# A change to a kernel

A Trainium2 kernel in raw Bass. Each change is traced through the code before it is run; then its result is given, and at the end why.

## The inputs

From the reference program:

~~~python
D_MODEL = 1024
BATCH = 1
SEQ = 256
DEPTH = 2
HEAD_DIM = 64
BRANCH_WIDTH = 256
N_HEADS_A = 4
IDX_HEADS = 4
IDX_DIM = 32
TOPK_MAX = 256
N_GROUPS_B = 4
GROUP_DIM_B = 64
CHUNK = 128
N_HEADS_C = 4
CONV_WIDTH = 3
Q_BLOCK = 128
ROPE_THETA = 10000.0
N_BRANCH = 4
N_EXPERT_GROUPS = 4
EXPERTS_PER_GROUP = 8
N_EXPERTS = N_EXPERT_GROUPS * EXPERTS_PER_GROUP
TOPK_IN_GROUP = 2
D_EXPERT = 256
MOE_BLOCK = 128
EPS = 1e-6
SPLIT_SIZES = (BRANCH_WIDTH, BRANCH_WIDTH, BRANCH_WIDTH,
               IDX_HEADS * IDX_DIM, IDX_DIM, IDX_HEADS,
               BRANCH_WIDTH, BRANCH_WIDTH,
               BRANCH_WIDTH, BRANCH_WIDTH, BRANCH_WIDTH,
               BRANCH_WIDTH, BRANCH_WIDTH, BRANCH_WIDTH,
               N_BRANCH * D_MODEL)
W_IN_COLS = sum(SPLIT_SIZES)
kernel_name = 'hybrid_gated_mixer_hmoe'
_drawn_inputs = setup_inputs
def setup_inputs(seed: int = 0) -> dict:
    key = jax.random.key(seed)
    ks = jax.random.split(key, 19)
    def nrm(k, shape, fan):
        return jax.random.normal(k, shape, jnp.float32) * fan ** -0.5
    def noise(k, shape, s):
        return jax.random.normal(k, shape, jnp.float32) * s
    return {
        'x': jax.random.normal(ks[0], (BATCH, SEQ, D_MODEL), jnp.float32),
        'positions': jnp.broadcast_to(jnp.arange(SEQ, dtype=jnp.int32), (BATCH, SEQ)),
        'norm1_g': 1.0 + noise(ks[1], (DEPTH, D_MODEL), 0.02),
        'w_in': nrm(ks[2], (DEPTH, D_MODEL, W_IN_COLS), D_MODEL),
        'sgu_ln_g': 1.0 + noise(ks[3], (DEPTH, BRANCH_WIDTH), 0.02),
        'sgu_ln_b': noise(ks[4], (DEPTH, BRANCH_WIDTH), 0.02),
        'w_spatial': nrm(ks[5], (DEPTH, N_GROUPS_B, CHUNK, CHUNK), CHUNK),
        'b_spatial': 1.0 + noise(ks[6], (DEPTH, N_GROUPS_B, CHUNK), 0.1),
        'conv_w': nrm(ks[7], (DEPTH, CONV_WIDTH, BRANCH_WIDTH), CONV_WIDTH),
        'w_branch': nrm(ks[8], (DEPTH, N_BRANCH, BRANCH_WIDTH, D_MODEL), BRANCH_WIDTH),
        'w_out': nrm(ks[9], (DEPTH, D_MODEL, D_MODEL), D_MODEL),
        'norm2_g': 1.0 + noise(ks[10], (DEPTH, D_MODEL), 0.02),
        'w_router_group': nrm(ks[11], (DEPTH, D_MODEL, N_EXPERT_GROUPS), D_MODEL),
        'b_router_group': noise(ks[12], (DEPTH, N_EXPERT_GROUPS), 0.01),
        'w_router_expert': nrm(ks[13], (DEPTH, D_MODEL, N_EXPERTS), D_MODEL),
        'b_router_expert': noise(ks[14], (DEPTH, N_EXPERTS), 0.01),
        'w_exp_gate': nrm(ks[15], (DEPTH, N_EXPERTS, D_MODEL, D_EXPERT), D_MODEL),
        'w_exp_up': nrm(ks[16], (DEPTH, N_EXPERTS, D_MODEL, D_EXPERT), D_MODEL),
        'w_exp_down': nrm(ks[17], (DEPTH, N_EXPERTS, D_EXPERT, D_MODEL), D_EXPERT),
        'norm_f_g': 1.0 + noise(ks[18], (D_MODEL,), 0.02),
    }
def setup_inputs(seed=0):
    import zlib
    import numpy as np
    out = dict(_drawn_inputs(seed))
    spreads = {}
    factors = {'sgu_ln_g': 3.628, 'sgu_ln_b': 3.573, 'b_router_group': 4.051, 'norm_f_g': 2.908}
    for name, (base, spread) in spreads.items():
        noise = np.random.default_rng([zlib.crc32(name.encode()), seed]).standard_normal(out[name].shape)
        drawn = base * np.exp(spread * noise) if base else spread * noise
        out[name] = __import__('jax').numpy.asarray(drawn.astype(out[name].dtype))
    for name, factor in factors.items():
        out[name] = (out[name] * factor).astype(out[name].dtype)
    return out
~~~

## The kernel

This version passes the check below. Parts that the changes do not touch are left out, as marked.

~~~python
import math
from contextlib import ExitStack
import numpy as np
import concourse.bass as bass
from concourse import mybir
F32 = mybir.dt.float32
F32R = mybir.dt.float32r
I32 = mybir.dt.int32
ACT = mybir.ActivationFunctionType
ALU = mybir.AluOpType
AX = mybir.AxisListType
D = 1024
T = 256
DEPTH = 2
P = 128
TT = T // P
C = D // P
# ... lines 18 to 22 left out
NE, NG, EG = 32, 4, 8
# ... lines 24 to 51 left out
GE = 4
GROUPS = NE // GE
SLOTS = 32
MAXPASS = T // SLOTS
# ... lines 56 to 70 left out
PG2, PBS, PCW, PBR = 0, C, C + 4, C + 10
NSMALL = PBR + NG + NE
PER_LAYER = dict(
    hi_done=2 * NU, lo_done=2 * NU, half_used=2 * NU, xn_act=1, xn_dve=1, tr_out=3, diag_ok=1, ir_mm=1, xT_mm=13, xT_hi=10, xT_lo=12,
    first=1, ws_T=1, ws_ready=1, block_out=22, rot_i=2, rot_a=2, idx_T=1, idx_out=1, rel_mm=2, rel_out=2,
    qk_T=1, qk_out=1, zc_mm=2, zc_out=2, zabs=4, zln=2, zarg=2, zexp=2, pT_mm=4, pT_out=4, pv_mm=4, y_out=4,
    conv_y=1, ln_var=1, ln_root=1, vn_dve=1, vn_done=1, sgu_mm=1, yb_done=1, yT_mm=3, yT_hi_out=4, yT_lo_out=4,
# ... lines 78 to 84 stand in the diff
          w_out, norm2_g, w_rg, b_rg, w_re, b_re, w_eg, w_eu, w_ed, norm_f_g, out):
    ctx = ExitStack()
    with ctx:
        def sb(name, shape, dt=F32):
            return ctx.enter_context(nc.sbuf_tensor(name, shape, dt))
# ... lines 90 to 98 left out
        hT_hi = over("hT_hi", [P, C, T], LATE + 4 * UNIT)
        hT_lo = over("hT_lo", [P, C, T], LATE + 5 * UNIT)
        yT_hi = over("yT_hi", [P, 2, 2, T], LATE + 6 * UNIT)
        yT_lo = over("yT_lo", [P, 2, 2, T], LATE + 6 * UNIT + HALF)
        hT = late[:, 4 * UNIT:5 * UNIT].rearrange("p (c t) -> p c t", c=C)
        x = sb("x", [P, TT, D])
        wide = sb("wide", [P, TT, D])
# ... lines 106 to 116 left out
        wr = sb("wr", [P, C, NG + NE])
# ... lines 118 to 125 left out
        slot_no = sb("slot_no", [P, SLOTS])
        slot_cur = sb("slot_cur", [P, SLOTS])
        slots_on = sb("slots_on", [P, SLOTS])
# ... lines 129 to 132 left out
        g_rows = sb("g_rows", [2 * DEPTH * C, P])
        gT = sb("gT", [P, 2 * DEPTH * C])
# ... lines 135 to 149 left out
        bdT = wide[:, 0, 0:512].rearrange("p (m t) -> p m t", m=2)
        ikT = wide[:, 0, 512:768]
# ... lines 152 to 154 left out
        merged = wide
        vn = idx
        diag = mb[:, 0:T].rearrange("p (t s) -> p t s", t=TT)
        pick = idx[:, :, 0:P]
        wpick = idx[:, :, P:2 * P]
        hG = [b_.rearrange("p (c s) -> p c s", c=C) for b_ in
# ... lines 161 to 164 left out
        hid = brf[0:SLOTS, 512:1024].rearrange("p (a f) -> p a f", a=2)
# ... lines 166 to 172 left out
        ps = ctx.enter_context(nc.psum_tensor("ps", [P, 8, 512], F32))
        def sem(name):
            return ctx.enter_context(nc.semaphore(name))
        st_loaded = [sem(f"st_loaded{i}") for i in range(MRING)]
        gu_loaded = [sem(f"gu_loaded{i}") for i in range(RP)]
        d_loaded = [sem(f"d_loaded{i}") for i in range(RD)]
        x_loaded1 = sem("x_loaded1")
        x_loaded, pos_loaded, g1_loaded, once_loaded = (sem("x_loaded"), sem("pos_loaded"), sem("g1_loaded"),
                                                        sem("once_loaded"))
        layer_loaded, gain_loaded = sem("layer_loaded"), sem("gain_loaded")
        out_stored, x_out = sem("out_stored"), sem("x_out")
        out_act, out_dve, gained = sem("out_act"), sem("out_dve"), sem("gained")
        tab, dve_c, pool_c = sem("tab"), sem("dve_c"), sem("pool_c")
        squares, root, inv_rms = sem("squares"), sem("root"), sem("inv_rms")
        hi_done, lo_done, half_used, xn_act, xn_dve = (
            sem("hi_done"), sem("lo_done"), sem("half_used"), sem("xn_act"), sem("xn_dve"))
        tr_out, diag_ok, ir_mm, gain_mm, gain_out = (
            sem("tr_out"), sem("diag_ok"), sem("ir_mm"), sem("gain_mm"), sem("gain_out"))
        xT_mm, xT_hi, xT_lo, first, ws_T = (
            sem("xT_mm"), sem("xT_hi"), sem("xT_lo"), sem("first"), sem("ws_T"))
        ws_ready, block_out, rot_i, rot_a, idx_T = (
            sem("ws_ready"), sem("block_out"), sem("rot_i"), sem("rot_a"), sem("idx_T"))
        idx_out, rel_mm, rel_out, qk_T, qk_out = (
            sem("idx_out"), sem("rel_mm"), sem("rel_out"), sem("qk_T"), sem("qk_out"))
        zc_mm, zc_out, zabs, zln, zarg = (
            sem("zc_mm"), sem("zc_out"), sem("zabs"), sem("zln"), sem("zarg"))
        zexp, pT_mm, pT_out, pv_mm, y_out = (
            sem("zexp"), sem("pT_mm"), sem("pT_out"), sem("pv_mm"), sem("y_out"))
        conv_y, ln_var, ln_root, vn_dve, vn_done = (
            sem("conv_y"), sem("ln_var"), sem("ln_root"), sem("vn_dve"), sem("vn_done"))
        sgu_mm, yb_done, yT_mm, yT_hi_out, yT_lo_out = (
            sem("sgu_mm"), sem("yb_done"), sem("yT_mm"), sem("yT_hi_out"), sem("yT_lo_out"))
        la_mm, la_max, la_exp, gate_prod, gate_sum = (
            sem("la_mm"), sem("la_max"), sem("la_exp"), sem("gate_prod"), sem("gate_sum"))
# ... lines 207 to 213 stand in the diff
        scat_T, scatT_out, gu_mm, silu_out = (
            sem("scat_T"), sem("scatT_out"), sem("gu_mm"), sem("silu_out"))
        hid_out, hid_T, hidT_out, down_mm = (
            sem("hid_out"), sem("hid_T"), sem("hidT_out"), sem("down_mm"))
        y_act, y_dve, scat_mm, x_add = sem("y_act"), sem("y_dve"), sem("scat_mm"), sem("x_add")
        x_slot, x_diff, x_pick, x_wpick, x_gath, x_hG = (
            sem("x_slot"), sem("x_diff"), sem("x_pick"), sem("x_wpick"), sem("x_gath"), sem("x_hG"))
        x_wT, x_scatT, x_load, x_gu, x_silu, x_hid = (
            sem("x_wT"), sem("x_scatT"), sem("x_load"), sem("x_gu"), sem("x_silu"), sem("x_hid"))
        x_end = sem("x_end")
        x_hT, x_hidT, x_dn, x_y, x_sc, x_sum = (
            sem("x_hT"), sem("x_hidT"), sem("x_dn"), sem("x_y"), sem("x_sc"), sem("x_sum"))
        def layer_count(layer):
            return lambda s_, v: (s_, PER_LAYER[s_.name] * layer + v)
        w_in_v = w_in.rearrange("l (c p) n -> l p c n", c=C)
        w_br_v = w_branch.rearrange("l b (k p) n -> l b p k n", p=P)
        w_out_v = w_out.rearrange("l (c p) n -> l p c n", p=P)
        w_eg_v = w_eg.rearrange("l e (p c) f -> (l e) p c f", c=C)
        w_eu_v = w_eu.rearrange("l e (p c) f -> (l e) p c f", c=C)
# ... lines 233 to 249 left out
        def load_mixer_unit(sp, u, l):
            kind = MIXER_UNITS[u]
            s = stage(u, l)
            if kind[0] == "in":
                _, c0, n, h = kind
                dst = slot(s).rearrange("p (k n) -> p k n", k=4)[:, :, 0:n]
                src = w_in_v[l][:, 4 * h:4 * h + 4, c0:c0 + n]
            elif kind[0] == "branch":
                dst = slot(s).rearrange("p (k n) -> p k n", k=2)
                src = w_br_v[l][kind[1]]
            else:
                dst = slot(s).rearrange("p (k n) -> p k n", k=2)
                src = w_out_v[l][:, 2 * kind[1]:2 * kind[1] + 2, :]
            sp.dma_start(dst, src).then_inc(st_loaded[s], 16)
# ... lines 264 to 281 left out
        def load_gate_up(sp, e, l):
            w = pair_slot(e, l)
            for part, src in enumerate((w_eg_v, w_eu_v)):
                sp.dma_start(w[:, part * UNIT:(part + 1) * UNIT].rearrange("p (c f) -> p c f", c=C),
# ... lines 286 to 303 left out
        def square_of_x(t):
            nc.scalar.activation(wide[:, t, :], x[:, t, :], ACT.Square, accum_out=ss[:, t:t + 1]).then_inc(squares, 1)
# ... lines 306 to 321 left out
        def g1_col(l, c):
            return gT[:, C * l + c:C * l + c + 1]
        def g2_col(l, c):
            return gT[:, C * (DEPTH + l) + c:C * (DEPTH + l) + c + 1]
        def keep_warm(k, bank_no):
            for _ in range(k):
                nc.tensor.matmul(ps[:, bank_no, 0:P], ones[:], ident[:], start=True, stop=True,
                                 skip_group_check=True)
        xp = [x[:, t, :].rearrange("p (q c) -> p c q", c=C) for t in range(TT)]
        xnp = [wide[:, t, :].rearrange("p (c q) -> p c q", c=C) for t in range(TT)]
        def bank(b, n=1):
            return ps[:, b, :] if n == 1 else ps[:, b:b + n, :]
        with nc.Block() as whole:
            @whole.tensor
            def _(pe):
                pe.wait_ge(pool_c, 2)
                keep_warm(13, 3)
# ... lines 339 to 342 left out
                for l in range(DEPTH):
                    L = layer_count(l)
                    mm = nc.tensor.matmul
# ... lines 346 to 349 left out
                    def three(dst, st, mv, start, stop):
                        mm(dst, st[0], mv[0], start=start, stop=False, skip_group_check=True)
                        mm(dst, st[0], mv[1], start=False, stop=False, skip_group_check=True)
                        return mm(dst, st[1], mv[0], start=False, stop=stop, skip_group_check=True)
# ... lines 354 to 363 left out
                    def in_half(v, use, layout):
# ... lines 365 to 369 left out
                        begin, end = chunks[0][0] == 0, chunks[-1][0] == C - 1
# ... lines 371 to 377 left out
                        elif layout == "transposed":
# ... lines 379 to 390 left out
                        if v < 4:
                            for c, k in chunks:
                                pe.wait_ge(*L(xT_lo, XT_GROUP_OF[c] + 1))
                                for dst, st, mv, opens in outs:
# ... lines 395 to 405 left out
                    def wide_unit(u, use, st, first_, last_):
                        for v in (2 * u, 2 * u + 1):
# ... lines 408 to 412 left out
                            for n, (hf, t) in enumerate(order):
# ... lines 414 to 419 left out
                                elif first_ and last_ and v % 2 == 1 and n == 1:
# ... lines 421 to 430 left out
                    def logits(qk, t, b0, done):
                        w = P * (t + 1)
                        for m in range(2):
                            for r in range(2):
                                ins = mm(ps[:, b0 + r, 256 * m:256 * m + w],
                                         qk[HD * r:HD * r + HD, m, P * t:P * t + P],
                                         qk[HD * r:HD * r + HD, 2 + m, 0:w], start=(m == 0), stop=True,
                                         skip_group_check=True)
# ... lines 439 to 445 left out
                    def pv(v, t, b0):
                        for s_, h in enumerate((0, 2, 1, 3)):
                            for b in range(t + 1):
                                ins = mm(ps[:, b0, HD * h:HD * h + HD], pT[:, b, s_, :],
                                         v[:, b, HD * h:HD * h + HD], start=(b == 0), stop=(b == t),
                                         skip_group_check=True)
# ... lines 452 to 459 left out
                    if l == 0:
                        pe.wait_ge(x_loaded, 16)
                        x_transposes(0, 0, C)
                        pe.wait_ge(g1_loaded, 32)
                        nc.tensor.transpose(ps[:, 2, 0:2 * DEPTH * C], g_rows[:], ident[0:2 * DEPTH * C, 0:2 * DEPTH * C])\
                            .then_inc(gain_mm, 1)
                        pe.wait_ge(x_loaded1, 16)
                        x_transposes(1, 0, C)
                    else:
                        for k in range(4):
                            pe.wait_ge(*layer_count(l - 1)(x_add, 4 * GROUPS - 3 + k))
                            x_transposes(k // 2, C // 2 * (k % 2), C // 2 * (k % 2) + C // 2)
# ... lines 472 to 479 left out
                    for t in range(TT):
                        ins = mm(ps[:, 6, P * t:P * t + P], ones[:], diag[:, t, :], start=(t == 0), stop=True,
                                 skip_group_check=True)
# ... lines 483 to 490 left out
                    for t, b0 in ((0, 4), (1, 6)):
                        w = P * (t + 1)
                        for h in range(IH):
                            dst = ps[:, 4, P * h:P * h + P] if t == 0 else ps[:, 6 + h // 2,
                                                                             T * (h % 2):T * (h % 2) + T]
                            ins = mm(dst, iqT[:, h, P * t:P * t + P], ikT[:, 0:w], start=True, stop=True,
                                     skip_group_check=True)
# ... lines 498 to 526 left out
                    for g in range(NG):
                        ins = mm(ps[:, 6, P * g:P * g + P], wsT[:, g, :], vn[:, :, HD * g:HD * g + HD],
                                 start=(g == 0), stop=True, skip_group_check=True)
# ... lines 530 to 585 left out
                    wide_unit(32, 22, m_tile(0), True, False)
                    pe.wait_ge(*L(gate_sum, 6))
                    m_transposes(4)
                    wide_unit(33, 22, m_tile(1), False, False)
                    pe.wait_ge(*L(xT_lo, 9))
# ... lines 591 to 597 stand in the diff
                            ins = nc.tensor.transpose(ps[:, 4 + 2 * t + c // 4, P * (c % 4):P * (c % 4) + P],
                                                      x[:, t, P * c:P * c + P], ident[:])
                            if c % 4 == 3:
                                ins.then_inc(xT_mm, 1)
                    for t in range(TT):
                        for c in range(C):
                            if c % 4 == 0:
                                pe.wait_ge(*(L(xT_lo, 10), L(xT_lo, 11), L(xT_lo, 12), L(xT_hi, 10))[2 * t + c // 4])
# ... lines 606 to 612 stand in the diff
                    mm(ps[:, 2, 32:96], ones[:], m0.broadcast_to([P, 2, NE]), start=False, stop=False,
                       skip_group_check=True)
# ... lines 615 to 627 stand in the diff
                    def gate_up(w, hg, i, b, done, second_half=None):
                        w = w.rearrange("p (s c f) -> p s c f", s=2, c=C)
                        for c in range(C):
                            if c == C // 2 and second_half is not None:
                                pe.wait_ge(*second_half)
                            for j in range(4):
                                ins = mm(ps[32 * j:32 * j + 32, b, 0:P], hg[:, c, SLOTS * i:SLOTS * i + SLOTS],
                                         w[:, :, c, 64 * j:64 * j + 64], start=(c == 0), stop=(c == C - 1))
                        ins.then_inc(done, 1)
                    def hid_transposes(par, done):
                        for k in range(2):
                            ins = nc.tensor.transpose(ps[:, 4, SLOTS * k:SLOTS * k + SLOTS], hid[:, par, k::2],
                                                      ident[0:SLOTS, 0:SLOTS])
                        ins.then_inc(done, 1)
                    def down(w, par, b, done):
                        w = w.rearrange("p (k d) -> p k d", k=2)
                        for k in range(2):
                            for q in range(4):
                                ins = mm(ps[32 * q:32 * q + 32, b, 0:256], hidT[:, par, k, :],
                                         w[:, k, 256 * q:256 * q + 256], start=(k == 0), stop=(k == 1))
                        ins.then_inc(done, 1)
                    def wpick_transposes(done):
                        for t in range(TT):
                            ins = nc.tensor.transpose(ps[:, 7, P * t:P * t + P], wpick[:, t, :], ident[:])
# ... lines 652 to 669 stand in the diff
                        if e >= 2:
                            pe.wait_ge(*L(y_act, e - 1))
                            pe.wait_ge(*L(y_dve, e - 1))
                        down(down_slot(e, l), e % 2, 5 + e % 2, down_mm)
                    def scatter_group(g, banks, in_turn):
                        pe.wait_ge(*L(scatT_out, g + 1))
                        pe.wait_ge(*L(y_act, GE * g + GE))
                        pe.wait_ge(*L(y_dve, GE * g + GE))
                        if g >= 1:
                            pe.wait_ge(*L(x_add, 4 * g))
                        for k in range(4):
                            t, hf = k // 2, k % 2
                            if k == 1 and g + 2 < GROUPS:
                                pe.wait_ge(*L(gath_out, 2 * (g + 2) + 1))
                            if k >= 2 and in_turn:
                                pe.wait_ge(*L(x_add, 4 * g + k - 1))
                            mm(bank(banks[k]), scatT[:, t, :], y_slots[g % 2][:, 512 * hf:512 * hf + 512],
                               start=True, stop=True).then_inc(scat_mm, 1)
                    def hid_expert(e):
                        pe.wait_ge(*L(hid_out, e + 1))
# ... lines 690 to 697 stand in the diff
                        g, i = e // GE, e % GE
                        if i == 0 and g + 1 < GROUPS:
                            gather_group(g + 1)
                        if i == 1 and g >= 1:
                            scatter_group(g - 1, (7, 0, 7, 0), True)
                        if i == 2:
                            pe.wait_ge(*L(wpick_ok, g + 1))
                            if g >= 1:
                                pe.wait_ge(*L(x_add, 4 * g - 1))
                            wpick_transposes(scat_T)
                        if e + 2 < NE:
                            gate_up_expert(e + 2)
                        if e + 1 < NE:
                            hid_expert(e + 1)
                        if e + 2 >= NE:
                            keep_warm(4, 1)
                        down_expert(e)
                        if e == NE // 2:
                            pe.wait_ge(*L(passes_ok, 1))
                            most = pe.value_load(npass[0:1, 0:1], min_val=1, max_val=MAXPASS)
                    keep_warm(4, 1)
                    scatter_group(GROUPS - 1, (7, 0, 1, 2), False)
# ... lines 720 to 725 left out
                def extra_pass():
                    n = pe.snap(extra)
                    pe.wait_ge(x_pick, n + 1)
                    gather(0, x_gath)
# ... lines 730 to 732 left out
                    for i in range(GE):
                        pe.wait_ge(x_load, 192 * n + 48 * (i + 1))
                        gate_up(x_pair, hG[0], i, 2, x_gu)
                        pe.wait_ge(x_hid, 4 * n + i + 1)
                        for k in range(2):
                            ins = mm(ps[:, 4, SLOTS * k:SLOTS * k + SLOTS], hid[:, 0, k::2],
                                     ident[0:SLOTS, 0:SLOTS], start=True, stop=True)
# ... lines 740 to 746 left out
                    for k in range(4):
                        t, hf = k // 2, k % 2
                        ins = mm(bank((7, 0, 1, 4)[k]), scatT[:, t, :], y_slots[0][:, 512 * hf:512 * hf + 512],
# ... lines 750 to 752 left out
                for l in range(DEPTH):
                    most, fork = passes[l]
                    nc.switch_bb(f"pe_more_{l}", parent=fork)
                    with pe.Fori(1, most):
                        with pe.Fori(0, GROUPS):
                            extra_pass()
                    pe.wait_ge(x_sum, pe.snap(extra))
                    keep_warm(1, 3)
# ... lines 761 to 763 left out
            def _(sp):
# ... lines 765 to 771 left out
                for l in range(DEPTH):
# ... lines 773 to 776 left out
                    for kind, e in FIRST_LOADS[l]:
# ... lines 778 to 780 left out
                        elif name == "yT":
                            sp.wait_ge(*L(half_used, 2 * NU - 4))
                        elif name in ("split", "lo0", "lo1", "hT1"):
                            sp.wait_ge(*L(half_used, 2 * NU))
                        elif name == "hT0":
# ... lines 786 to 807 left out
                    sp.wait_ge(*L(passes_ok, 1))
                    most = sp.value_load(npass[0:1, 0:1], min_val=1, max_val=MAXPASS)
                    def extra_pass(g):
                        n = sp.snap(extra)
                        for i in range(GE):
                            sp.wait_ge(x_dn, 4 * n + i + 1)
                            for part, src in enumerate((w_eg_v, w_eu_v)):
                                sp.dma_start(x_pair[:, part * UNIT:(part + 1) * UNIT]
                                             .rearrange("p (c f) -> p c f", c=C),
                                             src[l * NE + g * GE + i]).then_inc(x_load, 16)
                            sp.dma_start(x_down.rearrange("p (k d) -> p k d", k=2), w_ed_v[l * NE + g * GE + i])\
                                .then_inc(x_load, 16)
                        sp.reg_add(extra, extra, 1)
                    with sp.If(most > 1):
                        sp.wait_ge(*L(gu_mm, NE))
                        sp.wait_ge(*L(down_mm, NE))
                        with sp.Fori(1, most):
                            with sp.Fori(0, GROUPS) as g:
                                extra_pass(g)
                sp.wait_ge(*L(gu_mm, max(e for e in range(NE) if PAIRS[DEPTH - 1][e % RP] == 0) + 1))
                sp.dma_start(gain, norm_f_g.rearrange("(o n) -> o n", o=1).broadcast_to([P, D]))\
                    .then_inc(gain_loaded, 16)
                sp.wait_ge(out_dve, 1)
                sp.dma_start(out[0][P:2 * P, :], wide[:, 1, :]).then_inc(out_stored, 16)
                sp.wait_ge(out_stored, 16 * TT)
            @whole.scalar
            def _(act):
                act.dma_start(pos_i[:], positions[0].rearrange("(t p) -> p t", p=P),
                              allow_slow_non_contiguous=True).then_inc(pos_loaded, 16)
                for k, src in enumerate((norm1_g, norm2_g)):
                    act.dma_start(g_rows[DEPTH * C * k:DEPTH * C * (k + 1), :],
# ... lines 839 to 844 left out
                nc.scalar.activation(gT[:], ps[:, 2, 0:2 * DEPTH * C], ACT.Copy).then_inc(gain_out, 1)
                for l in range(DEPTH):
                    L = layer_count(l)
                    A = nc.scalar.activation
                    small = small_all[:, l, :]
# ... lines 850 to 855 left out
                    def block_evac(k, dst, b0, func=ACT.Copy, n=512):
# ... lines 857 to 860 left out
                        A(dst, ps[:, b0:b0 + 2, 0:n], func).then_inc(block_out, 1)
# ... lines 862 to 865 left out
                    def token_evac(k, dst, b0, func=ACT.Copy, n=512):
                        act.wait_ge(*L(half_used, 2 * LAST_UNIT[k] + 2))
                        for t in range(TT):
                            ins = A(dst[:, t, :], ps[:, b0 + t, 0:n], func, scale=ir[:, t:t + 1])
# ... lines 870 to 934 left out
                    A(qkT_c[:, 0:2, :], bank(0), ACT.Copy).then_inc(block_out, 1)
# ... lines 936 to 951 left out
                    A(cxT[:, 0:2, :], bank(0), ACT.Copy).then_inc(block_out, 1)
# ... lines 953 to 1014 left out
                    def mT_high(k, dst, b0):
                        for b in range(2):
                            act.wait_ge(*L(xT_mm, k + b + 2))
                            A(dst(b), ps[:, b0 + b, :], ACT.Copy).then_inc(xT_hi, 1)
# ... lines 1019 to 1037 left out
                    A(xnp[0], xp[0], ACT.Copy, scale=ir[:, 0:1]).then_inc(xn_act, 1)
# ... lines 1039 to 1045 left out
                    def hidT_of(e):
                        act.wait_ge(*L(hid_T, e + 1))
                        A(hidT[:, e % 2, :, :], ps[:, 4, 0:2 * SLOTS], ACT.Copy).then_inc(hidT_out, 1)
# ... lines 1049 to 1051 left out
                    for e in range(NE):
                        g, i = e // GE, e % GE
                        if i == 2:
                            act.wait_ge(*L(scat_T, g + 1))
                            A(scatT, ps[:, 7, 0:2 * P], ACT.Copy).then_inc(scatT_out, 1)
# ... lines 1057 to 1065 left out
                        if e == NE // 2:
                            act.wait_ge(*L(passes_ok, 1))
                            most = act.value_load(npass[0:1, 0:1], min_val=1, max_val=MAXPASS)
                    def extra_pass():
# ... lines 1070 to 1072 left out
                        for i in range(GE):
# ... lines 1074 to 1076 left out
                            A(hidT[:, 0, :, :], ps[:, 4, 0:2 * SLOTS], ACT.Copy).then_inc(x_hidT, 1)
# ... lines 1078 to 1089 left out
                for t in range(TT):
                    act.wait_ge(*layer_count(DEPTH - 1)(x_add, 4 * (GROUPS - 1) + 2 * t + 2))
# ... lines 1092 to 1095 left out
                nc.scalar.activation(wide[:, 0, :], xg[:, 0, :], ACT.Copy, scale=ir[:, 0:1]).then_inc(out_act, 1)
                act.wait_ge(out_act, 1)
                act.dma_start(out[0][0:P, :], wide[:, 0, :]).then_inc(out_stored, 16)
            @whole.gpsimd
            def _(pool):
# ... lines 1101 to 1131 left out
                def layer_load(layer):
                    for k, src in enumerate((sgu_ln_g, sgu_ln_b)):
                        pool.dma_start(lnp[:, k, :], src[layer].rearrange("(o n) -> o n", o=1)
                                       .broadcast_to([P, BW])).then_inc(layer_loaded, 16)
# ... lines 1136 to 1155 left out
                for l in range(DEPTH):
# ... lines 1157 to 1217 left out
                    nc.gpsimd.tensor_tensor(slot_cur[:], slot_no[:], ones[:, 0:SLOTS], ALU.mult).then_inc(x_slot, 1)
# ... lines 1219 to 1223 left out
                    pool.wait_ge(*L(passes_ok, 1))
                    for g in range(GROUPS):
                        pool.wait_ge(*L(pick_ok, g + 1))
                        if g >= 1:
                            pool.wait_ge(*L(scat_T, g))
# ... lines 1229 to 1231 left out
                        ins.then_inc(wpick_ok, 1)
# ... lines 1233 to 1250 left out
                    with pool.If(most > 1):
                        pool.wait_ge(*L(x_add, 4 * GROUPS))
# ... lines 1253 to 1259 left out
            def _(dve):
# ... lines 1261 to 1298 left out
                for l in range(DEPTH):
                    L = layer_count(l)
                    small = small_all[:, l, :]
# ... lines 1302 to 1343 left out
                    def select_mask(t):
                        dst = score_of[t]
                        link(V.tensor_scalar(dst, dst, TAKEN / 1.5, MASKED, ALU.is_gt, ALU.mult))
                        link(V.tensor_tensor(dst, dst, mask_a[:, P:] if t == 0 else mask_a[:], ALU.add))
                    def stick_logits(t, b0):
# ... lines 1349 to 1353 left out
                        V.scalar_tensor_tensor(zc[:, :, 0:w],
# ... lines 1355 to 1357 left out
                                               .broadcast_to([P, NH, w]), ALU.mult, ALU.add).then_inc(zc_out, 1)
# ... lines 1359 to 1450 left out
                    def gate(j, use):
                        hf = j % 2
                        dve.wait_ge(*L(block_out, use + 1))
                        dst = merged[:, :, 512 * hf:512 * hf + 512] if j < 2 else sig[:]
                        V.tensor_tensor(dst, sig[:], br[:, hf, :, :], ALU.mult).then_inc(gate_prod, 1)
                    def mT_low(k, dst, hi_part, b0):
                        for b in range(2):
                            dve.wait_ge(*L(xT_hi, k + b + 2))
                            V.tensor_tensor(dst(b), ps[:, b0 + b, :].rearrange("p (k t) -> p k t", k=2),
# ... lines 1460 to 1480 left out
                    V.tensor_tensor(wsT[:], bank(4).rearrange("p (g t) -> p g t", g=NG),
                                    incl_T[:].rearrange("p (o t) -> p o t", o=1).broadcast_to([P, NG, P]),
                                    ALU.mult).then_inc(ws_ready, 1)
                    lo(6)
                    scaled_evac(2, qkT_c[:, 2:4, :], bank(1))
# ... lines 1486 to 1489 left out
                    scaled_evac(3, bdT, bank(3))
# ... lines 1491 to 1497 left out
                    scaled_evac(4, cxT[:, 2:4, :], bank(1))
# ... lines 1499 to 1559 left out
                    for t in range(TT):
                        dve.wait_ge(*(L(mid_mm, 1), L(half_used, 2 * NU))[t])
                        for hf in range(2):
                            xs = x[:, t, 512 * hf:512 * hf + 512]
                            ins = V.tensor_tensor(xs, xs, bank(2 * hf + t), ALU.add)
# ... lines 1565 to 1567 left out
                    for k in range(3):
                        t, c0 = k // 2, 4 * (k % 2)
                        g2_part = gT[:, C * (DEPTH + l) + c0:C * (DEPTH + l) + c0 + 4]\
                            .rearrange("p (c o) -> p c o", o=1).broadcast_to([P, 4, P])
                        dve.wait_ge(*L(xT_mm, 9 + k + 1))
                        V.tensor_tensor(hT[:, c0:c0 + 4, P * t:P * t + P],
                                        bank(4 + k).rearrange("p (c s) -> p c s", c=4),
# ... lines 1575 to 1577 left out
                    V.tensor_scalar(xnp[1], xp[1], ir[:, 1:2], None, ALU.mult).then_inc(xn_dve, 1)
                    dve.wait_ge(once_loaded, 16 * SMALL_LOADS)
                    for t in range(TT):
                        dve.wait_ge(*L(route_mm, t + 1))
                        ins = V.scalar_tensor_tensor(rl[:, t, :], ps[:, t, 0:NG + NE], ir[:, t:t + 1],
                                                     small[:, PBR:PBR + NG + NE], ALU.mult, ALU.add)
# ... lines 1584 to 1588 left out
                    def bc(ap, w):
                        return ap.rearrange("p (t o) -> p t o", o=1).broadcast_to([P, TT, w])
# ... lines 1591 to 1599 left out
                    sel = r3(40, NG).rearrange("p t (g o) -> p t g o", o=1).broadcast_to([P, TT, NG, EG])
# ... lines 1601 to 1607 left out
                    V.tensor_tensor(r3(64, EG), ing, ranked[:, :, 0:1].broadcast_to([P, TT, EG]), ALU.subtract)\
# ... lines 1609 to 1615 left out
                    both4 = both.rearrange("p t (o e) -> p t o e", o=1).broadcast_to([P, TT, NG, EG])
                    V.tensor_tensor(m4, sel, both4, ALU.mult).then_inc(member_ok, 1)
                    def pick_group(g):
                        if g >= 1:
                            dve.wait_ge(*L(gath_mm, 2 * g))
                            dve.wait_ge(*L(wpick_ok, g))
                        V.tensor_tensor(pick.rearrange("p t (i s) -> p t i s", i=GE),
                                        rankm[:, :, GE * g:GE * g + GE].rearrange("p t (i o) -> p t i o", o=1)
                                        .broadcast_to([P, TT, GE, SLOTS]),
                                        slot_no[:].rearrange("p (o a s) -> p o a s", o=1, a=1)
                                        .broadcast_to([P, TT, GE, SLOTS]), ALU.is_equal).then_inc(pick_ok, 1)
# ... lines 1627 to 1634 left out
                    link(V.tensor_tensor(part, r3(16, EG), both, ALU.mult))
                    link(V.tensor_reduce(sum_e, part, AX.X, ALU.add))
                    link(V.tensor_tensor(sum_e, sum_e, sum_g, ALU.mult))
                    link(V.reciprocal(sum_e, sum_e))
                    link(V.tensor_tensor(part, part, bc(sum_e, EG), ALU.mult))
# ... lines 1640 to 1658 stand in the diff
                                                  ps[32 * j:32 * j + 32, b, 64:128], ALU.mult)
                        return ins
                    def hidden_expert(e):
                        dve.wait_ge(*L(silu_out, e + 1))
                        hidden(e % 2, 2 + e % 2).then_inc(hid_out, 1)
                    def add_group(g, banks):
                        for k in range(4):
                            t, hf = k // 2, k % 2
# ... lines 1667 to 1675 stand in the diff
                        if i == 0 and g + 1 < GROUPS:
                            gather_out(g + 1)
                        if i == 1 and g >= 1:
                            add_group(g - 1, (7, 0, 7, 0))
                        if i == GE - 1 and g + 2 < GROUPS:
                            pick_group(g + 2)
                        if e + 2 < NE:
                            hidden_expert(e + 2)
                        dve.wait_ge(*L(down_mm, e + 1))
                        for q in (2, 3):
                            ins = V.tensor_copy(y_slots[g % 2][SLOTS * i:SLOTS * i + SLOTS, 256 * q:256 * q + 256],
                                                ps[32 * q:32 * q + 32, 5 + e % 2, 0:256])
                        ins.then_inc(y_dve, 1)
                        if e == NE // 2:
                            dve.wait_ge(*L(passes_ok, 1))
                            most = dve.value_load(npass[0:1, 0:1], min_val=1, max_val=MAXPASS)
                    add_group(GROUPS - 1, (7, 0, 1, 2))
                    def extra_pass():
                        n = dve.snap(extra)
                        dve.wait_ge(x_diff, n + 1)
                        V.tensor_scalar(pick, pick, 0.0, None, ALU.is_equal).then_inc(x_pick, 1)
                        dve.wait_ge(x_gath, n + 1)
                        for b in range(2):
                            ins = gather_evac(hG[0], b)
                        ins.then_inc(x_hG, 1)
                        for i in range(GE):
# ... lines 1702 to 1704 left out
                            for q in range(4):
                                ins = V.tensor_copy(y_slots[0][SLOTS * i:SLOTS * i + SLOTS, 256 * q:256 * q + 256],
# ... lines 1707 to 1709 left out
                        for k in range(4):
                            t, hf = k // 2, k % 2
                            xs = x[:, t, 512 * hf:512 * hf + 512]
                            ins = V.tensor_tensor(xs, xs, bank((7, 0, 1, 4)[k]), ALU.add)
                        ins.then_inc(x_sum, 1)
                        dve.reg_add(extra, extra, 1)
                    with dve.If(most > 1):
                        with dve.Fori(1, most):
                            with dve.Fori(0, GROUPS):
# ... lines 1719 to 1723 left out
                for t in range(TT):
                    dve.wait_ge(*layer_count(DEPTH - 1)(x_add, 4 * (GROUPS - 1) + 2 * t + 2))
# ... lines 1726 to 1729 left out
                V.tensor_scalar(wide[:, 1, :], xg[:, 1, :], ir[:, 1:2], None, ALU.mult).then_inc(out_dve, 1)
# ... lines 1731 to 1748 left out
~~~

## The check

Each version is built for the chip and then run in the instruction-level simulator with its race detector on. The run must end, and the outputs must be finite and agree with the reference within bounds. A version can fail by a data race, a semaphore race, a deadlock, NaN or inf, wrong values, a read of memory that it has not written, or a refusal by the build. The simulator fills memory that was never written with NaN and refuses most reads of bytes that still belong to an earlier tile.

## Change 1, to the kernel above

~~~diff
--- before.py
+++ after.py
@@ -78,7 +78,7 @@
     la_mm=2, la_max=2, la_exp=2, gate_prod=8, gate_sum=6, mid_mm=1, wide_mm=4, x_mid=2,
     route_mm=2, gmax=1, gexp=1, emax=1, eexp=1, member_ok=1,
     rank_mm=1, passes_ok=1,
-    pick_ok=GROUPS, wpick_ok=GROUPS, gath_mm=2 * GROUPS, gath_out=2 * GROUPS, scat_T=GROUPS, scatT_out=GROUPS,
+    lead_mm=1, lead_out=1, pick_ok=GROUPS, wpick_ok=GROUPS, gath_mm=2 * GROUPS, gath_out=2 * GROUPS, scat_T=GROUPS, scatT_out=GROUPS,
     gu_mm=NE, silu_out=NE, hid_out=NE, hid_T=NE, hidT_out=NE, down_mm=NE, y_act=NE, y_dve=NE,
     scat_mm=4 * GROUPS, x_add=4 * GROUPS)
 def build(nc, x_in, positions, norm1_g, w_in, sgu_ln_g, sgu_ln_b, w_spatial, b_spatial, conv_w, w_branch,
@@ -207,7 +207,7 @@
         mid_mm, x_mid, route_mm, gmax = sem("mid_mm"), sem("x_mid"), sem("route_mm"), sem("gmax")
         gexp, emax, eexp, member_ok, rank_mm = (
             sem("gexp"), sem("emax"), sem("eexp"), sem("member_ok"), sem("rank_mm"))
-        passes_ok = sem("passes_ok")
+        passes_ok, lead_mm, lead_out = sem("passes_ok"), sem("lead_mm"), sem("lead_out")
         wide_mm = sem("wide_mm")
         pick_ok, wpick_ok, gath_mm, gath_out = (
             sem("pick_ok"), sem("wpick_ok"), sem("gath_mm"), sem("gath_out"))
@@ -591,7 +591,6 @@
                     wide_unit(34, 22, m_tile(2), False, False)
                     wide_unit(35, 22, m_tile(3), False, True)
                     pe.wait_ge(layer_loaded, 16 * 5 * (l + 1))
-                    keep_warm(4, 7)
                     for t in range(TT):
                         pe.wait_ge(*L(x_mid, t + 1))
                         for c in range(C):
@@ -606,7 +605,7 @@
                             ins = mm(ps[:, t, 0:NG + NE], hT[:, c, P * t:P * t + P], wr[:, c, :],
                                      start=(c == 0), stop=(c == C - 1), skip_group_check=True)
                         ins.then_inc(route_mm, 1)
-                    keep_warm(11, 7)
+                    keep_warm(8, 7)
                     pe.wait_ge(*L(member_ok, 1))
                     m0, m1 = member[:, 0:1, :], member[:, 1:2, :]
                     mm(ps[:, 2, 0:64], incl_T[:], member[:], start=True, stop=False, skip_group_check=True)
@@ -615,13 +614,13 @@
                     mm(ps[:, 2, 64:96], ones[:], m1, start=False, stop=True, skip_group_check=True)\
                         .then_inc(rank_mm, 1)
                     keep_warm(5, 7)
-                    def gather(g, dst_done):
+                    def gather(g, dst_done, s0=0):
                         for b in range(2):
                             for c in range(4):
                                 cc = 4 * b + c
                                 for t in range(TT):
-                                    ins = mm(ps[:, b, P * c:P * c + P], wide[:, t, P * cc:P * cc + P],
-                                             pick[:, t, :], start=(t == 0), stop=(t == TT - 1),
+                                    ins = mm(ps[:, b, P * c + s0:P * c + P], wide[:, t, P * cc:P * cc + P],
+                                             pick[:, t, s0:], start=(t == 0), stop=(t == TT - 1),
                                              skip_group_check=True)
                             if dst_done is gath_mm or b == 1:
                                 ins.then_inc(dst_done, 1)
@@ -652,18 +651,27 @@
                         ins.then_inc(done, 1)
                     def gather_group(g):
                         pe.wait_ge(*L(pick_ok, g + 1))
-                        if g == 0:
-                            pe.wait_ge(*L(xn_act, 1))
-                            pe.wait_ge(*L(xn_dve, 1))
                         if g >= 3:
                             pe.wait_ge(*L(x_add, 4 * (g - 2)))
-                        gather(g, gath_mm)
+                        gather(g, gath_mm, SLOTS if g == 0 else 0)
+                    def gather_lead():
+                        pe.wait_ge(*L(pick_ok, 1))
+                        pe.wait_ge(*L(xn_act, 1))
+                        pe.wait_ge(*L(xn_dve, 1))
+                        for c in range(C):
+                            for t in range(TT):
+                                ins = mm(ps[:, 4, SLOTS * c:SLOTS * c + SLOTS], wide[:, t, P * c:P * c + P],
+                                         pick[:, t, 0:SLOTS], start=(t == 0), stop=(t == TT - 1), skip_group_check=True)
+                        ins.then_inc(lead_mm, 1)
                     def gate_up_expert(e):
                         pe.wait_ge(*gu_loads(e, l))
-                        if e % GE == 0:
+                        first_of = 1 if e < GE else 0
+                        if e == 0:
+                            pe.wait_ge(*L(lead_out, 1))
+                        elif e % GE == first_of:
                             pe.wait_ge(*L(gath_out, 2 * (e // GE) + 1))
                         gate_up(pair_slot(e, l), hG[e // GE % 2], e % GE, 2 + e % 2, gu_mm,
-                                L(gath_out, 2 * (e // GE) + 2) if e % GE == 0 else None)
+                                L(gath_out, 2 * (e // GE) + 2) if e and e % GE == first_of else None)
                     def down_expert(e):
                         pe.wait_ge(*d_loads(e, l))
                         pe.wait_ge(*L(hidT_out, e + 1))
@@ -690,8 +698,9 @@
                         if e >= 1:
                             pe.wait_ge(*L(hidT_out, e))
                         hid_transposes(e % 2, hid_T)
+                    gather_lead()
+                    gate_up_expert(0)
                     gather_group(0)
-                    gate_up_expert(0)
                     gate_up_expert(1)
                     hid_expert(0)
                     for e in range(NE):
@@ -1640,19 +1649,24 @@
                     V.tensor_tensor(wt[:].rearrange("p t (g e) -> p t g e", g=NG), sel,
                                     part.rearrange("p t (o e) -> p t o e", o=1)
                                     .broadcast_to([P, TT, NG, EG]), ALU.mult)
+                    dve.wait_ge(*L(lead_mm, 1))
+                    V.tensor_tensor(hG[0][:, :, 0:SLOTS], ps[:, 4, 0:C * SLOTS].rearrange("p (c s) -> p c s", c=C),
+                                    small[:, PG2:PG2 + C].rearrange("p (c o) -> p c o", o=1).broadcast_to([P, C, SLOTS]),
+                                    ALU.mult).then_inc(lead_out, 1)
                     link(V.tensor_reduce(cnts, ps[:, 2, 64:96], AX.X, ALU.max))
                     beyond = prod32.rearrange("p t g e -> p (t g e)")[:, 0:MAXPASS]
                     link(V.tensor_tensor(beyond, cnts.broadcast_to([P, MAXPASS]), limits[:], ALU.is_gt))
                     link(V.tensor_reduce(cnts, beyond, AX.X, ALU.add))
                     V.tensor_copy(npass[:], cnts[0:1, :]).then_inc(passes_ok, 1)
-                    def gather_evac(dst, b):
-                        return V.tensor_tensor(dst[:, 4 * b:4 * b + 4, :], bank(b).rearrange("p (c s) -> p c s", c=4),
+                    def gather_evac(dst, b, s0=0):
+                        return V.tensor_tensor(dst[:, 4 * b:4 * b + 4, s0:],
+                                               bank(b).rearrange("p (c s) -> p c s", c=4)[:, :, s0:],
                                                small[:, PG2 + 4 * b:PG2 + 4 * b + 4]
-                                               .rearrange("p (c o) -> p c o", o=1).broadcast_to([P, 4, P]), ALU.mult)
+                                               .rearrange("p (c o) -> p c o", o=1).broadcast_to([P, 4, P - s0]), ALU.mult)
                     def gather_out(g):
                         for b in range(2):
                             dve.wait_ge(*L(gath_mm, 2 * g + b + 1))
-                            gather_evac(hG[g % 2], b).then_inc(gath_out, 1)
+                            gather_evac(hG[g % 2], b, SLOTS if g == 0 else 0).then_inc(gath_out, 1)
                     def hidden(par, b):
                         for j in range(4):
                             ins = V.tensor_tensor(hid[:, par, 64 * j:64 * j + 64], silu[32 * j:32 * j + 32, par, :],
@@ -1667,9 +1681,9 @@
                             dve.wait_ge(*L(scat_mm, 4 * g + k + 1))
                             xs = x[:, t, 512 * hf:512 * hf + 512]
                             V.tensor_tensor(xs, xs, bank(banks[k]), ALU.add).then_inc(x_add, 1)
+                    hidden_expert(0)
                     gather_out(0)
                     pick_group(1)
-                    hidden_expert(0)
                     hidden_expert(1)
                     for e in range(NE):
                         g, i = e // GE, e % GE
~~~

### Trace

1. Hunks in order.
- `PER_LAYER` gains `lead_mm=1, lead_out=1`.
- Two semaphores are created under those names.
- `keep_warm(4, 7)` before the x transposes is removed (PSUM bank 7).
- `keep_warm(11, 7)` becomes `keep_warm(8, 7)`.
- `gather` takes `s0` and narrows its output columns in banks 0 and 1 and its `pick` operand.
- `gather_group` loses the `xn_act` and `xn_dve` waits. A new `gather_lead` writes bank 4 columns 0:256. `gate_up_expert` waits `lead_out` for e=0, and moves the `gath_out` waits of group 0 to e=1.
- PE order becomes lead, `gate_up_expert(0)`, `gather_group(0)`, `gate_up_expert(1)`.
- DVE evacuates bank 4 into `hG[0][:, :, 0:32]` and increments `lead_out`, ahead of the count reduction. `gather_evac` takes `s0`.
- `hidden_expert(0)` moves ahead of `gather_out(0)`.

2. Semaphore counts. `lead_mm` and `lead_out` each rise once per layer, and `L` turns value 1 into l+1. Layer 0 waits for 1 and layer 1 for 2, each with one incrementing instruction. The names passed to `sem` match the keys that `PER_LAYER[s_.name]` looks up. Counts agree.

3. Removed warm-up matmuls. They increment nothing and have no wait of their own, so no count changes. Does the remaining `keep_warm(8, 7)` meet a reader of bank 7? Before it, PE passed `L(xT_hi, 10)` at t=1, c=4, which is the evacuation of the last transpose bank, 4 + 2 + 1 = 7. The warm-up products in bank 7 are not among the lead's operands. Closed by that wait.

4. Is bank 4 free for `gather_lead`? The transposes `ps[:, 4 + 2 * t + c // 4, ...]` fill it for t=0, c<4. DVE reads it at k=0, and PE waits `L(xT_lo, 10)` before the first route matmul. PE runs `gather_lead` later on the same queue, so that reader has finished. The next writer of bank 4 is `hid_transposes`, after `gate_up_expert(0)` has waited `lead_out`. Bank 4 is safe on both sides.

5. Lead arithmetic. For c=0 the output is columns 0:32, for c=4 128:160, for c=7 224:256. Each column block runs t=0 with start and t=1 without, back to back. The Trainium skill's PSUM page says a `first_mm` clears the written bits of the whole bank, not its data. The next block's start therefore leaves finished sums intact, and no block is left half accumulated. The DVE read is `ps[:, 4, 0:256]` viewed as [128, 8, 32]. The gains are `small[:, 0:8]` broadcast to [128, 8, 32], and the output is `hG[0][:, :, 0:32]`. Shapes agree, with one PSUM input.

6. Operands of the lead. It waits `pick_ok` 1, `xn_act` 1 and `xn_dve` 1, so `pick` and both halves of `wide` are written. `gather_group(0)` dropped the two xn waits, but it follows the lead on the same PE queue. Those removed waits are replaced.

7. The rest of group 0. With s0=32 the matmuls write columns 128c+32 to 128c+128 of banks 0 and 1, and `gather_evac` reads `[:, :, 32:]`, 96 slots, with a gain broadcast of `P - s0` = 96. No unwritten column is read. For expert 1, `e % GE == first_of` is 1 == 1, so it waits `gath_out` 1, then 2 at c=4. Expert 4 has first_of 0 and waits 3 and 4. Expert 5 has 1 against 0 and needs no new wait. Slots 0:32 come only from the lead, and expert 0 reads just those.

8. Does the reordered start deadlock? PE: lead, then `lead_out`, expert 0, gather 0, then expert 1 on `gath_out`. DVE: `lead_mm`, the lead evacuation, the counts, `hidden_expert(0)` on `silu_out` 1, then `gather_out(0)`. The silu needs `gu_mm` 1, which PE gives without needing the later DVE steps. No cycle appears in the printed lines.

9. What does `gate_up_expert(0)` write, and who still reads there? Its bank argument is `2 + e % 2` = 2. Each `gate_up` matmul writes `ps[32 * j:32 * j + 32, 2, 0:P]`, so for j=0..3 all 128 partitions of bank 2, columns 0:128, the first with start=True. Bank 2 also holds the rank products: `mm(ps[:, 2, 64:96], ones[:], m1, ...)` finishing with `rank_mm`. DVE reads the count part by `link(V.tensor_reduce(cnts, ps[:, 2, 64:96], AX.X, ALU.max))`.

10. Which order holds between those two? In the old code expert 0 waited `gath_out` 1, whose increment stands after the reduction in DVE's program, behind linked operations that depend on it. Now expert 0 waits only `pe.wait_ge(*L(lead_out, 1))` and its weight loads. DVE's new instruction carries `.then_inc(lead_out, 1)` and stands immediately before the reduction. The increment therefore shows that the lead evacuation is complete and says nothing of the reduction after it.

11. Could another wait close it? `pe.wait_ge(*gu_loads(e, l))` concerns weight loads; its body is left out, but the printed SP wait on `passes_ok` stands after the load section. `second_half` is None for e=0. PE's own wait on `passes_ok` comes only at e == 16. `dve_c`, presumably behind `link`, is not waited by PE in the printed lines. Nothing printed orders the reduction before the matmuls.

12. Consequence. When weights are ready, PE starts the bank 2 matmuls as soon as `lead_out` rises, while DVE reads columns 64:96 of the same bank, all quadrants. These are the same bytes: columns 64:96 lie inside 0:128. The skill's PSUM page calls a TensorE write with a VectorE read in one bank and quadrant a collision, with no arbitration. If the values were caught late, `cnts`, and so `npass`, could be wrong too.

13. Remaining place: `hidden_expert(0)` moved earlier reads bank 2 after `silu_out` 1 and writes `hid`, and `gather_out(0)` writes slots 32 and up of `hG[0]`, which expert 0 does not read. No further conflict in the printed lines.

14. Weighing. The unordered pair in bank 2, expert 0's gate/up matmuls against the count reduction, exists in both layers on every schedule, because no semaphore path joins them, and a race detector should report it before any value comparison. Wrong pass counts would be a later symptom. The forecast is a data race.

Verdict before the run: it fails with a data race (chance of passing: 4 in 100).

### Result

The version failed with a data race.

~~~text
PsumBankConflict: PSUM bank conflict (core 0): PE WRITE(ps) and the earlier DVE READ(ps) both use PSUM bank 2, partitions 0-31, and nothing orders them: the earlier instruction is DVE instruction #275 and engine PE is only synchronized with DVE instructions through #274.
Prior Instruction I-9890 : DVE TensorReduce out=[dt.float32@br_set+1792:[[2048, 128], [1, 1]]] in=[dt.float32@ps_set+1088:[[4096, 128], [1, 32]]] op=AluOpType.max axis=AxisListType.X  update:S[dve_c]++1
Current Instruction I-1440 :  PE Matmult wait:S[lead_out]>=1 out=[dt.float32@ps_set+1024:[[4096, 32], [1, 128]]] in=[dt.float32@ring_set+18432:[[24576, 128], [2048, 2], [1, 64]], dt.float32@qkr_set:[[1024, 128], [1, 32]]] start_tensor_calc=True stop_tensor_calc=False tile_size=(128, 32) tile_position=(0, 0) 
  Fi
~~~

## Trying a fix

Steps 9 to 11 of the trace found this fault. The prior `TensorReduce`, DVE #275, is the `cnts` reduction; #274 is the lead evacuation; the PE `Matmult` waiting `lead_out` is expert 0's first. The increment must follow the whole count chain.

~~~diff
--- before.py
+++ after.py
@@ -1650,8 +1650,4 @@
                                     part.rearrange("p t (o e) -> p t o e", o=1)
                                     .broadcast_to([P, TT, NG, EG]), ALU.mult)
-                    dve.wait_ge(*L(lead_mm, 1))
-                    V.tensor_tensor(hG[0][:, :, 0:SLOTS], ps[:, 4, 0:C * SLOTS].rearrange("p (c s) -> p c s", c=C),
-                                    small[:, PG2:PG2 + C].rearrange("p (c o) -> p c o", o=1).broadcast_to([P, C, SLOTS]),
-                                    ALU.mult).then_inc(lead_out, 1)
                     link(V.tensor_reduce(cnts, ps[:, 2, 64:96], AX.X, ALU.max))
                     beyond = prod32.rearrange("p t g e -> p (t g e)")[:, 0:MAXPASS]
@@ -1659,4 +1655,8 @@
                     link(V.tensor_reduce(cnts, beyond, AX.X, ALU.add))
                     V.tensor_copy(npass[:], cnts[0:1, :]).then_inc(passes_ok, 1)
+                    dve.wait_ge(*L(lead_mm, 1))
+                    V.tensor_tensor(hG[0][:, :, 0:SLOTS], ps[:, 4, 0:C * SLOTS].rearrange("p (c s) -> p c s", c=C),
+                                    small[:, PG2:PG2 + C].rearrange("p (c o) -> p c o", o=1).broadcast_to([P, C, SLOTS]),
+                                    ALU.mult).then_inc(lead_out, 1)
                     def gather_evac(dst, b, s0=0):
                         return V.tensor_tensor(dst[:, 4 * b:4 * b + 4, s0:],
~~~

`lead_out` now rises after the reduction and its linked successors, so expert 0 cannot write bank 2 under that read. The lead still precedes `gather_out(0)`. Counts stay one per layer, and `lead_mm` needs nothing from the count chain, so no cycle arises. Placing it after `passes_ok` also keeps expert 0's silu behind the scratch reads. The risk left is an overlap in left-out lines between early expert 0 work and other storage; a pass is likely. Chance of passing: 87 in 100.

The patched version passed the check.

The patched version passed the simulator check; it was not run on a chip. The patch cures the fault but adds more order than this fault needs. "The increment must follow the whole count chain" is not true of this fault: of that chain only the first `V.tensor_reduce` reads bank 2. Keeping `silu` behind the later scratch reads guards against an overlap guessed from left-out lines. What is given up is expert 0's overlap with the rest of the count chain.

## Why change 1 failed

The rule comes from the Trainium skill's PSUM page: a TensorE write and a VectorE read of one bank and quadrant need an order between them. Before the change, expert 0's wait on `gath_out` gave it, since DVE increments `gath_out` after the reduction. A chip that overlaps the two raises `PSUM_COLLISION` and can read wrong data, so a chip is exposed too; how often is not run.

The trace in hindsight. The forecast before the first run, a data race, was right, by the true cause. Steps 9 to 11 decided it, and they hold.

Steps 10 and 11 leaned on the bodies of `link` and `gu_loads`, which are left out; the message settles both for this pair, since it finds PE synchronized with DVE only up to the instruction before the reduction. The patched version keeps the lead in bank 4, the 32-slot split and the new order of experts, so the closures in steps 2 to 8 and 13 agree with its run; a simulator pass does not settle them for a chip.

To carry over. When a consumer's wait moves to an earlier increment, list every earlier access by another engine to the buffers and PSUM banks the consumer overwrites, and check that each one is ordered before the overwrite, by that increment, by another wait or by a barrier.
